# A change to a kernel

A Trainium2 kernel in raw Bass. Each change is traced through the code before it is run; then its result is given, and at the end why.

## The inputs

From the reference program:

~~~python
D_MODEL = 1024
BATCH = 1
SEQ = 512
DEPTH = 2
S5_WIDTH = D_MODEL // 2
S5_GROUP_CH = 16
S5_GROUPS = S5_WIDTH // S5_GROUP_CH
S5_STATE = 64
LRU_WIDTH = D_MODEL // 2
LRU_BLOCKS = 8
LRU_BLOCK_DIM = LRU_WIDTH // LRU_BLOCKS
CONV_WIDTH = 4
RG_C = 8.0
EVEN_IN = S5_WIDTH + 2 * LRU_WIDTH
EVEN_OUT = S5_WIDTH + LRU_WIDTH
MLA_HEADS = 8
Q_LORA = 384
KV_LORA = 256
NOPE_DIM = 128
ROPE_DIM = 64
V_DIM = 128
QK_DIM = NOPE_DIM + ROPE_DIM
MLA_IN = Q_LORA + KV_LORA + ROPE_DIM
ROPE_THETA = 10000.0
Q_BLOCK = 128
N_GROUPS = 8
EXPERTS_PER_GROUP = 8
N_EXPERTS = N_GROUPS * EXPERTS_PER_GROUP
TOP_K = 2
D_EXPERT = 256
MOE_BLOCK = 128
N_EVEN = (DEPTH + 1) // 2
N_ODD = DEPTH // 2
RMS_EPS = 1e-6
NEG_INF = -1e30
kernel_name = "hybrid_s5_rglru_mla_hmoe"
~~~

The reference program's inputs, by name, type and shape:

~~~text
x: float32 [1, 512, 1024]
positions: int32 [1, 512]
ev_norm: float32 [1, 1024]
ev_w_in: float32 [1, 1024, 1536]
s5_lambda_re: float32 [1, 32, 64]
s5_lambda_im: float32 [1, 32, 64]
s5_log_dt: float32 [1, 32]
s5_b_re: float32 [1, 32, 64, 16]
s5_b_im: float32 [1, 32, 64, 16]
s5_c_re: float32 [1, 32, 16, 64]
s5_c_im: float32 [1, 32, 16, 64]
s5_d: float32 [1, 32, 16]
s5_glu_w: float32 [1, 512, 512]
s5_glu_b: float32 [1, 512]
lru_conv_w: float32 [1, 4, 512]
lru_conv_b: float32 [1, 512]
lru_wa: float32 [1, 8, 64, 64]
lru_ba: float32 [1, 512]
lru_wi: float32 [1, 8, 64, 64]
lru_bi: float32 [1, 512]
lru_lambda: float32 [1, 512]
ev_w_out: float32 [1, 1024, 1024]
od_norm: float32 [1, 1024]
mla_w_in: float32 [1, 1024, 704]
mla_cq_norm: float32 [1, 384]
mla_ckv_norm: float32 [1, 256]
mla_w_uq: float32 [1, 384, 1536]
mla_w_ukv: float32 [1, 256, 2048]
mla_q_norm: float32 [1, 192]
mla_k_norm: float32 [1, 192]
mla_w_o: float32 [1, 1024, 1024]
ffn_norm: float32 [2, 1024]
moe_w_group: float32 [2, 1024, 8]
moe_b_group: float32 [2, 8]
moe_w_expert: float32 [2, 1024, 64]
moe_b_expert: float32 [2, 64]
moe_w1: float32 [2, 64, 1024, 256]
moe_w3: float32 [2, 64, 1024, 256]
moe_w2: float32 [2, 64, 256, 1024]
~~~

## The kernel

This version passes the check below. Parts that the changes do not touch are left out, as marked.

~~~python
import math
import concourse.bass as bass
from concourse import mybir
from contextlib import ExitStack
import numpy as np
F32 = mybir.dt.float32
I32 = mybir.dt.int32
ALU = mybir.AluOpType
ACT = mybir.ActivationFunctionType
AX = mybir.AxisListType
P = 128
D = 1024
T = 512
TC = T // P
KC = D // P
# ... lines 16 to 21 left out
QL, KVL, NOPE, ROPE, VD = 384, 256, 128, 64, 128
# ... lines 23 to 25 left out
NG, EG = 8, 8
NE = NG * EG
DE = 256
FC = DE // P
CAP = 32
ROWS = 4 * CAP
# ... lines 32 to 52 left out
NP = len(ORDER)
NBLK = NP
TIMES = [(p, r) for p, b in enumerate(ORDER) for _, _, r in strips(b)]
WHEN = {r: t for t, (p, r) in enumerate(TIMES)}
PASS_AT = [p for p, r in TIMES]
# ... lines 58 to 61 left out
def shape_constants():
# ... lines 63 to 70 left out
    c[:, C_LATE + STATIC:C_LATE + NE] = 1.0
    c[:, C_ROW:C_ROW + NE] = -256.0
    c[:, C_ROW:C_ROW + 4] = -32.0 * np.arange(4)
    c[:, C_ROW + 4:C_ROW + 6] = (384.0, 352.0)
    c[:, C_WIDE + STATIC:C_WIDE + NE] = 1.0
# ... lines 76 to 80 left out
        np.float32(10000.0), np.arange(0, ROPE, 2, dtype=np.float32) / np.float32(ROPE), dtype=np.float32)
    return c
def hybrid_decoder(nc, a, out):
    ctx = ExitStack()
    with ctx:
        def sb(name, shape, dt=F32):
            return ctx.enter_context(nc.sbuf_tensor(name, shape, dt))
        def sem(name):
            return ctx.enter_context(nc.semaphore(name))
        ring = [sb(f"ring{b}", [P, 3, KC * DE]) for b in range(RING)]
        x = sb("x", [P, TC, D])
        rega = sb("region_a", [P, TC * D])
        regb = sb("region_b", [P, KC * T])
        wbuf = sb("wbuf", [P, 2 * KC * 512])
        gain = sb("gain", [P, D])
# ... lines 96 to 100 left out
        elist = sb("elist", [1, NE], I32)
        ovi = sb("ovi", [1, OVMAX + 2], I32)
        ps = ctx.enter_context(nc.psum_tensor("ps", [P, 8, 512], F32))
# ... lines 104 to 119 left out
        hT = regb[:, :].rearrange("p (k t) -> p k t", k=KC)
        hrow = [nc.dram_tensor(f"hrow{l}", [T, D], F32, kind="Internal").ap() for l in range(2)]
# ... lines 122 to 150 left out
        V, S, G, TE = nc.vector, nc.scalar, nc.gpsimd, nc.tensor
# ... lines 152 to 159 left out
        def norm_sums(n):
            for c in range(TC):
# ... lines 162 to 164 left out
                S.activation(root[:, c:c + 1], ssq[:, c:c + 1], ACT.Sqrt, bias=eps, scale=1.0 / D)\
# ... lines 166 to 171 left out
        def norm_rows(n, c):
# ... lines 173 to 176 left out
            V.scalar_tensor_tensor(h[:, c, :], x[:, c, :], rstd[:, c:c + 1], gain[:, :],
# ... lines 178 to 234 left out
        b0 = [gain[:, i * 512:(i + 1) * 512].rearrange("p (s n) -> p s n", s=NS5) for i in range(2)]
# ... lines 236 to 248 left out
        gT = regb[:, 0:2048].rearrange("p (m t) -> p m t", m=MT)
        glu = regb[:, 2048:4096].rearrange("p (k n) -> p k n", k=MT)
# ... lines 251 to 293 left out
        wout = [w.rearrange("p (k n) -> p k n", k=KC) for w in (wbuf[:, 0:4096], regb[:, :])]
# ... lines 295 to 497 left out
        def toep_out(q, bank):
            S.wait_ge(s_s5p, TT + q + 1)
            src = ps[:, bank, :].rearrange("p (s n) -> p s n", s=4)
            for i in range(LC):
                r = slice(32 * i, 32 * i + 32)
                S.activation(toep[r, 4 * q:4 * q + 4, 32 * i:P], src[r, :, 32 * i:P], ACT.Copy)\
# ... lines 504 to 739 left out
        wukv = regb[:, :].rearrange("p (k n) -> p k n", k=2)
# ... lines 741 to 769 left out
        ropea, ropek, ropes, ropec = [gain[:, i * 128:(i + 1) * 128]
                                      .rearrange("p (c d) -> p c d", c=TC) for i in range(4)]
        qcc, qss, qcs, qsc = [gain[:, 512 + i * 128:640 + i * 128].rearrange("p (c d) -> p c d", c=TC) for i in range(4)]
        krot = gain[:, 0:256].rearrange("p (c d) -> p c d", c=TC)
# ... lines 774 to 780 left out
        s_win, s_wuq, s_ukv = sem("s_win"), sem("s_wuq"), sem("s_ukv")
# ... lines 782 to 801 left out
        UBANK = (4, 5, 6, 7, 0, 1, 2, 3)
# ... lines 803 to 814 left out
        def odd_tensor():
# ... lines 816 to 827 left out
            for u, (kind, c, n) in enumerate(UNITS):
# ... lines 829 to 848 left out
                else:
# ... lines 850 to 855 left out
                    for j in range(4):
                        if n < 2:
                            src = qi[c % 2][:, 4 * n + j, 0:NOPE]
                        elif n in (3, 4):
                            src = ki[c % 2][:, 4 * (n - 3) + j, :]
                        else:
                            src = rp[c % 2][:, 8 * (n // 3) + 2 * j:8 * (n // 3) + 2 * j + 2, :]\
                                .rearrange("p h d -> p (h d)")
                        last = TE.transpose(bank[:, j * P:(j + 1) * P], src, ident)
# ... lines 865 to 934 left out
        def odd_scalar():
# ... lines 936 to 967 left out
            for u, (kind, c, n) in enumerate(UNITS):
                bank = ps[:, UBANK[u % 8], :]
                S.wait_ge(s_q, u + 1)
                if kind == "q":
# ... lines 972 to 980 left out
                    continue
                if kind == "kv":
# ... lines 983 to 992 left out
                    continue
                src = bank.rearrange("p (h t) -> p h t", h=4)
                cc = slice(c * P, (c + 1) * P)
                if n < 2:
                    S.activation(qTn[:, 4 * n:4 * n + 4, cc], src, ACT.Copy, scale=gnq).then_inc(s_qa, 1)
                elif n in (3, 4):
                    S.activation(kTn[:, 4 * (n - 3):4 * (n - 3) + 4, cc], src, ACT.Copy, scale=gnk).then_inc(s_qa, 1)
                else:
                    S.activation((qTr, kTr)[n // 3][:, :, cc], src, ACT.Copy).then_inc(s_qa, 1)
# ... lines 1002 to 1023 left out
        def odd_vector():
# ... lines 1025 to 1060 left out
            def key_copies(c):
                if c >= 2:
                    V.wait_ge(s_q, unit("t", c - 2, 5) + 1)
                for n in range(4):
                    u = unit("kv", c, n)
                    V.wait_ge(s_q, u + 1)
                    src = ps[:, UBANK[u % 8], :].rearrange("p (h d) -> p h d", h=2)
                    V.tensor_copy(ki[c % 2][:, 2 * n:2 * n + 2, :], src[:, :, 0:NOPE]).then_inc(s_qv, 1)
# ... lines 1069 to 1089 left out
            def rotation(c, part):
                q_, p_ = qi[c % 2], rp[c % 2]
                def turn(t):
                    return t[:, c:c + 1, :].to_broadcast([P, H, half])
                t1, t2 = q_[:, :, NOPE:NOPE + half], q_[:, :, NOPE + half:QK]
                f1, f2 = p_[:, 0:8, 0:half], p_[:, 0:8, half:ROPE]
                if part == 0:
                    V.tensor_tensor(rt[0], t2, turn(qss), ALU.mult)
                    V.tensor_tensor(rt[1], t1, turn(qcs), ALU.mult)
                    V.tensor_tensor(f1, t1, turn(qcc), ALU.mult)
                else:
                    tt(f2, t2, turn(qsc), ALU.mult)
# ... lines 1102 to 1144 left out
                    b = m % 3
                    V.wait_ge(s_ex, m + 1)
                    vlink(V.reciprocal(ri[:, b:b + 1], rs[:, b:b + 1]))
                    nk = (HEADS[m][0] + 1) * P
                    V.tensor_scalar(pr[m % 6][:, 0:nk], pr[m % 6][:, 0:nk], ri[:, b:b + 1], None, ALU.mult)\
                        .then_inc(s_pn, 1)
                if n >= 8 and n % 2 == 0:
                    g = (n - 8) // 2
                    V.wait_ge(s_o, 2 * g + 2)
                    c, p = PAIRS[g]
                    V.tensor_copy(oT[:, 2 * p:2 * p + 2, c * P:(c + 1) * P],
                                  ps[:, 6 + g % 2, 0:256].rearrange("p (h t) -> p h t", h=2)).then_inc(s_oe, 1)
            outproj_vector(1)
        s_ang0 = sem("s_ang0")
        rwb = sb("rwb", [P, KC, 72])
        rbias = sb("rbias", [P, 72])
        R, R2 = scr[:, 0:1024], scr[:, 1024:2048]
        t8e = R2[:, 192:224].rearrange("p (c g) -> p c g", c=TC)
        s8 = R2[:, 224:256].rearrange("p (c g) -> p c g", c=TC)
        j8 = R2[:, 256:320].rearrange("p (j c e) -> p j c e", j=2, c=TC)
        u8 = R2[:, 320:352].rearrange("p (c e) -> p c e", c=TC)
        oh = R2[:, 352:384].rearrange("p (c g) -> p c g", c=TC)
        t8 = R2[:, 384:416].rearrange("p (c g) -> p c g", c=TC)
        eg = R2[:, 416:448].rearrange("p (c g) -> p c g", c=TC)
        o1 = R2[:, 448:480].rearrange("p (c g) -> p c g", c=TC)
        o2 = R2[:, 480:512].rearrange("p (c g) -> p c g", c=TC)
        o12 = R2[:, 448:512].rearrange("p (j c e) -> p j c e", j=2, c=TC)
        e1, e2, e3 = R2[:, 0:64], R2[:, 64:128], R2[:, 128:192]
        mm = R2[:, 512:768].rearrange("p (c e) -> p c e", c=TC)
        wk = R2[:, 768:1024].rearrange("p (c e) -> p c e", c=TC)
        eqt = scr[0:NE, 2432:2432 + NE]
        ovb, ovs = scr[:, 2048:2112], scr[:, 2112:2176]
        turn_of, wide = scr[:, 2176:2240], scr[:, 2240:2304]
        cnts = scr[:, 2304:2368]
        tokf, gatef = scr[:, 2368:2368 + NBLK], scr[:, 2400:2400 + NBLK]
        hid = scr[:, 2432:2432 + DE]
        hidT = scr[:, 2688:2688 + FC * ROWS].rearrange("p (f s) -> p f s", f=FC)
        ovw = R2[0:1, :].rearrange("p (i e) -> p i e", i=16)
        gmx, v1, v2, pg, g12, tm, vd = small(4), small(4), small(4), small(4), small(8), small(4), small(4)
        rk8, code8, wide8, over8, far8, dest8, blk8 = (small(8) for _ in range(7))
        ov8, ovd = small(8), small(8)
        rk4 = scr[:, 2688:2704].rearrange("p (c e) -> p c e", c=TC)
        hn, ecol = small(1), small(1)
        ovf = small(OVMAX + 2)
        xtr = regb[:, 0:KC * ROWS].rearrange("p (k s) -> p k s", k=KC)
# ... lines 1190 to 1196 stand in the diff
        XR = 2 * CAP
        xhot = R[:, 0:TC * XR].rearrange("p (c s) -> p c s", c=TC)
        xhotg = R[:, 256:256 + TC * XR].rearrange("p (c s) -> p c s", c=TC)
        xxtr = R[:, 512:1024].rearrange("p (k s) -> p k s", k=KC)
        xback = R2[0:XR, 0:512].rearrange("p (c t) -> p c t", c=TC)
        xtmp = R2[:, 512:768].rearrange("p (c s) -> p c s", c=TC)
        xtmp2 = R2[:, 768:1024].rearrange("p (c s) -> p c s", c=TC)
        xhid = R2[0:XR, 512:768]
        xhidT = R2[:, 768:768 + FC * XR].rearrange("p (f s) -> p f s", f=FC)
        xyo = regb[0:XR, 3072:4096]
        w13 = [ring[b][:, 0:2, :] for b in range(RING)]
# ... lines 1208 to 1219 stand in the diff
            return max(u for u in range(t) if UP_SLOT[u] == UP_SLOT[t])
        def strip_slots(q):
            return [(slice(at, at + n), WHEN[r]) for at, n, r in strips(ORDER[q])]
        s_rw = sem("s_rw")
        s_lg = sem("s_lg")
        s_gu = sem("s_gu")
        s_re = sem("s_re")
        s_rt = sem("s_rt")
        s_rc = sem("s_rc")
        s_hst = sem("s_hst")
        s_oh0, s_fr, s_fre = sem("s_oh0"), sem("s_fr"), sem("s_fre")
        s_hot, s_tab, s_dst = sem("s_hot"), sem("s_tab"), sem("s_dst")
        s_ec, s_er, s_el = sem("s_ec"), sem("s_er"), sem("s_el")
        s_xi = [sem(f"s_xi{j}") for j in range(2)]
        s_xtp, s_xte = sem("s_xtp"), sem("s_xte")
        s_up, s_si, s_ac = sem("s_up"), sem("s_si"), sem("s_ac")
        s_ht, s_hte = sem("s_ht"), sem("s_hte")
        s_sel = sem("s_sel")
        s_dn, s_ye = sem("s_dn"), sem("s_ye")
        s_cb, s_ca = sem("s_cb"), sem("s_ca")
        s_wl = [[sem(f"s_wl{l}{nh}") for nh in range(2)] for l in range(2)]
        s_yl = [[sem(f"s_yl{l}{nh}") for nh in range(2)] for l in range(2)]
        s_ov = sem("s_ov")
        s_ow = [sem(f"s_ow{l}") for l in range(2)]
        s_ostep = [sem(f"s_ostep{l}") for l in range(2)]
# ... lines 1245 to 1250 stand in the diff
                TE.matmul(ps[:, 7, :], ident, tcount, start=True, stop=True)
        def route_tensor(l):
            n = 1 + 2 * l
            norm_transposes(n, 0)
            norm_transposes(n, 1)
            norm_transposes(n, 2)
            TE.wait_ge(s_rw, 48 * l + 48)
            lg = ps[:, 0, 0:TC * 72].rearrange("p (c n) -> p c n", c=TC)
            def logits(c):
                TE.wait_ge(s_eva, TC * n + c + 1)
                TE.wait_ge(s_evv, TC * n + c + 1)
                if c == 0:
                    TE.matmul(lg, ident, rbias[:, None, :].to_broadcast([P, TC, 72]), start=True, stop=False)
                for k in range(KC):
                    last = TE.matmul(lg[:, c, :], hT[:, k, c * P:(c + 1) * P], rwb[:, k, :],
                                     start=False, stop=c == TC - 1 and k == KC - 1)
                return last
            logits(0)
            logits(1)
            norm_transposes(n, 3)
            logits(2)
            logits(3).then_inc(s_lg, 1)
            keep_clock(5)
            TE.wait_ge(s_rt, l + 1)
            rk = ps[:, 4, 0:TC * NE]
            TE.matmul(rk, tri, mm[:, :, :], start=True, stop=False)
            for b in range(TC - 1):
                last = TE.matmul(rk[:, (b + 1) * NE:TC * NE], ones, mm[:, b:b + 1, :].to_broadcast([P, TC - 1 - b, NE]),
                                 start=False, stop=b == TC - 2)
            last.then_inc(s_rc, 1)
            for b in range(TC):
                last = TE.matmul(ps[:, 5, 0:NE], ones, mm[:, b, :], start=b == 0, stop=b == TC - 1)
            last.then_inc(s_rc, 1)
            for nh in range(2):
                for c in range(TC):
                    TE.wait_ge(s_oh0, TC * l + c + 1)
                    last = TE.matmul(ps[:, 2 + nh, :], oh0[:, c, :], h[:, c, nh * 512:(nh + 1) * 512],
                                     start=c == 0, stop=c == TC - 1)
                last.then_inc(s_fr, 1)
            TE.wait_ge(s_ec, l + 1)
            TE.matmul(ps[0:1, 7, 0:NE], ecol[0:NE, :], ident[0:NE, 0:NE], start=True, stop=True).then_inc(s_er, 1)
        def places_tensor(l):
            TE.wait_ge(s_hot, l + 1)
            for j in range(8):
                last = TE.matmul(ps[:, 3, 0:2 * NBLK], hot_s[:, j, :], hot_v[:, j, :, :], start=j == 0, stop=j == 7)
# ... lines 1296 to 1302 left out
        def of_choice(out, src):
            ohb = oh[:, :, :, None].to_broadcast([P, TC, NG, EG])
            tt(wk[:, :, :].rearrange("p c (g e) -> p c g e", g=NG), src, ohb, ALU.mult)
# ... lines 1306 to 1310 left out
        def route_vector(l):
            lg = ps[:, 0, 0:TC * 72].rearrange("p (c n) -> p c n", c=TC)
            V.wait_ge(s_lg, l + 1)
# ... lines 1314 to 1330 left out
            rk = ps[:, 4, 0:TC * NE].rearrange("p (c e) -> p c e", c=TC)
            V.wait_ge(s_rc, 2 * l + 1)
            vlink(V.tensor_copy(rk4, rk[:, :, 0:4]))
            for c in range(TC):
                oc = oh0[:, c, :].rearrange("p (e s) -> p e s", e=4)
                tt(oc, tcount[:, None, 0:CAP].to_broadcast([P, 4, CAP]),
                   rk4[:, c, :][:, :, None].to_broadcast([P, 4, CAP]), ALU.is_equal)
                V.tensor_tensor(oc, oc, mm[:, c, 0:4][:, :, None].to_broadcast([P, 4, CAP]), ALU.mult).then_inc(s_oh0, 1)
            of_choice(rk8, rk.rearrange("p c (g e) -> p c g e", g=NG))
            V.wait_ge(s_rc, 2 * l + 2)
            vlink(V.tensor_copy(cnts, ps[:, 5, 0:NE]))
            turns(l)
            expert_list(l)
            places(l)
        def turns(l):
            late, row, two = (con[:, i:i + NE] for i in (C_LATE, C_ROW, C_WIDE))
            stt(e1, cnts, CAP + 0.5, late, ALU.is_gt, ALU.mult)
            vlink(V.tensor_tensor_scan(e2, ones[:, 0:NE], e1, 0.0, ALU.mult, ALU.add))
            ts(hn, e2[:, NE - 1:NE], -(STATIC - 1.0), ALU.add)
            stt(e3, e2, 2.0, tcount[:, 0:NE], ALU.mult, ALU.subtract)
            stt(e3, e3, hn, e1, ALU.subtract, ALU.mult)
            stt(e1, e2, e2[:, NE - 1:NE], late, ALU.subtract, ALU.mult)
            tt(e3, e3, e1, ALU.subtract)
            tt(turn_of, e3, tcount[:, 0:NE], ALU.add)
            stt(wide, turn_of, STATIC + HEAVY - 0.5, two, ALU.is_lt, ALU.mult)
            ts(e1, turn_of, float(STATIC + HEAVY), ALU.min, 32.0, ALU.mult)
            stt(e1, turn_of, 32.0, e1, ALU.mult, ALU.add)
            ts(e2, turn_of, STATIC + HEAVY - 0.5, ALU.is_gt, 64.0, ALU.mult)
            tt(e1, e1, e2, ALU.add)
            tt(e1, e1, row, ALU.add)
            stt(e1, wide, 8192.0, e1, ALU.mult, ALU.add)
        def places(l):
            of_choice(code8, by_expert(e1))
            V.wait_ge(s_er, l + 1)
            V.tensor_copy(elist[:, :], ps[0:1, 7, 0:NE]).then_inc(s_el, 1)
            gates(l)
            ts(wide8, code8, 8191.5, ALU.is_gt)
            stt(over8, wide8, -float(CAP), rk8, ALU.mult, ALU.add)
            ts(far8, over8, CAP - 0.5, ALU.is_gt, FAR, ALU.mult)
            stt(dest8, wide8, -8192.0, code8, ALU.mult, ALU.add)
            tt(dest8, dest8, rk8, ALU.add)
            tt(dest8, dest8, far8, ALU.add)
            ts(blk8, dest8, 1.0 / ROWS, ALU.mult, -(ROWS - 1) / (2.0 * ROWS), ALU.add)
            ts(blk8, blk8, ROUND, ALU.add)
            ts(blk8, blk8, -ROUND, ALU.add)
            stt(dest8, blk8, -float(ROWS), dest8, ALU.mult, ALU.add)
            tt(hot_b, tcount[:, None, 0:NBLK].to_broadcast([P, 8, NBLK]),
# ... lines 1378 to 1383 stand in the diff
            V.wait_ge(s_re, 2 * l + 2)
            vlink(V.reduce_sum(pg, t8e, AX.X))
            vlink(V.reciprocal(pg, pg))
            ts(v2, v1, 1.0, ALU.add)
            vlink(V.reciprocal(v2, v2))
            tt(g12[:, 0:4], pg, v2, ALU.mult)
            tt(g12[:, 4:8], g12[:, 0:4], v1, ALU.mult)
        def expert_list(l):
            ts(eqt, turn_of[0:NE, :], con[0:NE, C_PIX:C_PIX + 1], ALU.is_equal)
            tt(eqt, eqt, tcount[0:NE, 0:NE], ALU.mult)
            V.reduce_sum(ecol[0:NE, :], eqt, AX.X).then_inc(s_ec, 1)
        def index_vector(l):
            V.wait_ge(s_tab, l + 1)
            V.tensor_scalar(blkidx[:, :], ps[:, 3, 0:NBLK], float(NOROW), None, ALU.add).then_inc(s_dst, 1)
        def tables_vector(l):
            ts(tokf, ps[:, 3, 0:NBLK], float(NOROW), ALU.add)
            vlink(V.tensor_copy(gatef, ps[:, 3, NBLK:2 * NBLK]))
        def pick(n):
            q = n % NP
            b = ORDER[q]
            if q:
                V.wait_ge(s_cb, 8 * n)
            V.tensor_scalar(back.rearrange("p c t -> p (c t)"), tcount, tokf[:, b:b + 1], gatef[:, b:b + 1],
                            ALU.is_equal, ALU.mult).then_inc(s_sel, 1)
        def extra_places(l):
            ts(ovb, cnts, 1.0 / CAP, ALU.mult, -(CAP + 1) / (2.0 * CAP), ALU.add)
            ts(ovb, ovb, ROUND, ALU.add)
            ts(ovb, ovb, -ROUND, ALU.add)
            tt(ovb, ovb, wide, ALU.subtract)
            ts(ovb, ovb, 0.0, ALU.max)
            vlink(V.tensor_tensor_scan(ovs, ones[:, 0:NE], ovb, 0.0, ALU.mult, ALU.add))
            tt(ovb, ovs, ovb, ALU.subtract)
            of_choice(ov8, by_expert(ovb))
            stt(ov8, ov8, float(CAP), over8, ALU.mult, ALU.add)
            stt(ovd, ov8, -float(CAP), far8, ALU.add, ALU.add)
            ts(ovd, ovd, -FAR, ALU.add)
        def extra_counts(l):
            for i in range(2):
                tt(ovw[:, :, :], ovs[0:1, None, :].to_broadcast([1, 16, NE]),
                   con[0:1, C_I + 16 * i:C_I + 16 * (i + 1)][:, :, None].to_broadcast([1, 16, NE]), ALU.is_le)
                vlink(V.reduce_sum(ovf[0:1, 16 * i:16 * (i + 1)], ovw[:, :, :], AX.X))
            ts(ovf[0:1, 0:32], ovf[0:1, 0:32], float(NE - 1), ALU.min)
            ts(ovf[0:1, 32:33], ovs[0:1, NE - 1:NE], 0.5, ALU.mult, 0.25, ALU.add)
            ts(ovf[0:1, 32:33], ovf[0:1, 32:33], ROUND, ALU.add)
            ts(ovf[0:1, 32:33], ovf[0:1, 32:33], -ROUND, ALU.add)
            vlink(V.tensor_copy(ovi[0:1, :], ovf[0:1, :]))
            V.nop().then_inc(s_ov, 1)
        def route_scalar(l):
# ... lines 1432 to 1434 left out
            for nh in range(2):
                S.wait_ge(s_fr, 2 * l + nh + 1)
                S.activation(xin[0][:, nh * 512:(nh + 1) * 512], ps[:, 2 + nh, :], ACT.Copy).then_inc(s_fre, 1)
# ... lines 1438 to 1443 left out
        def hid_block(v, f):
            return v.rearrange("p (q f) -> p f q", f=FC)[:, f, :]
        SUMS = (3, 4, 6, 7)
        DIRECT = (NP - 3, NP - 2)
        def gather(n):
            l, q = n // NP, n % NP
            if q > 1:
                G.wait_ge(s_xtp, 2 * (n - 1))
            b = ORDER[q]
            G.indirect_dma_start(xin[q % 2], None, hrow[l], bass.IndirectOffsetOnAxis(ap=blkidx[:, b:b + 1], axis=0),
                                 bounds_check=T - 1, oob_is_err=False).then_inc(s_xi[q % 2], 16)
        def moe_gpsimd(l):
            G.wait_ge(s_root, TC * (2 * l + 2))
            glink(G.memset(xin[1], 0.0))
            G.wait_ge(s_hst, 64 * l + 64)
            G.wait_ge(s_dst, l + 1)
            for q in range(1, NP):
                gather(NP * l + q)
        def te_rows(n):
            l, q = n // NP, n % NP
            if q:
                TE.wait_ge(s_xi[q % 2], 16 * ((NP - 1 + q % 2) // 2 * l + (q + 1) // 2))
                TE.wait_ge(s_xte, 2 * n)
            else:
                TE.wait_ge(s_fre, 2 * l + 2)
            for k in range(KC):
                last = TE.transpose(ps[:, k // 4, (k % 4) * ROWS:(k % 4 + 1) * ROWS], xin_block(q % 2, k), ident)
                if k % 4 == 3:
                    last.then_inc(s_xtp, 1)
        def te_up(n):
            l, q = n // NP, n % NP
            TE.wait_ge(s_xte, 2 * n + (2 if q else 1))
            for r, t in strip_slots(q):
                TE.wait_ge(s_w13[UP_SLOT[t]], 32 * up_turn(l, t))
            if q:
                TE.wait_ge(s_ac, n)
            for k in range(KC):
                if k == 4:
                    TE.wait_ge(s_xte, 2 * n + 2)
                for r, t in strip_slots(q):
                    last = TE.matmul(ps[r, 2, :], xtr[:, k, r], up_weights(UP_SLOT[t], k),
                                     start=k == 0, stop=k == KC - 1)
            last.then_inc(s_up, 1)
        def te_hidden(n):
            TE.wait_ge(s_ac, n + 1)
            if n:
                TE.wait_ge(s_hte, n)
            for f in range(FC):
                last = TE.transpose(ps[:, 5, f * ROWS:(f + 1) * ROWS], hid_block(hid, f), ident)
            last.then_inc(s_ht, 1)
        def te_down(n):
            l, q = n // NP, n % NP
# ... lines 1496 to 1511 stand in the diff
            TE.wait_ge(s_ye, 2 * (n - n // NP) + 2)
            TE.wait_ge(s_sel, n + 1)
            for i in range(8):
                if 8 * n + i > 3:
                    TE.wait_ge(s_ca, 8 * n + i - 3)
                TE.matmul(ps[:, SUMS[i % 4], :], back[:, i // 2, :], yo[:, (i % 2) * 512:(i % 2 + 1) * 512],
                          start=True, stop=True).then_inc(s_cb, 1)
        LAST = (3, 4, 0, 1, 2, 5, 6, 7)
        def te_combine_last(l):
            n = NP * l + NP - 1
            TE.wait_ge(s_sel, n + 1)
            for nh in range(2):
                TE.wait_ge(s_yl[l][nh], 1)
                for c in range(TC):
                    TE.matmul(ps[:, LAST[4 * nh + c], :], back[:, c, :], yo[:, nh * 512:(nh + 1) * 512],
                              start=True, stop=True).then_inc(s_cb, 1)
        def moe_tensor(l):
            te_rows(NP * l)
            for q in range(NP):
                n = NP * l + q
                te_up(n)
                if q == 0:
                    places_tensor(l)
                if 0 < q < NP - 1:
                    if q - 1 not in DIRECT:
                        te_combine(n - 1)
                    te_rows(n + 1)
                te_hidden(n)
                te_down(n)
                if q == 0:
                    te_rows(n + 1)
                if q in DIRECT:
                    te_combine(n)
                if q == NP - 1:
                    te_combine_last(l)
                if q == NP - 2:
                    extra_tensor(l, overflow(TE, l))
        def moe_scalar(l):
            def rows(n):
                if n % NP == 0:
                    S.wait_ge(s_xtp, 2 * n + 1)
                    if n:
                        S.wait_ge(s_up, n)
                    S.activation(xtr[:, 0:4, :].rearrange("p k s -> p (k s)"), ps[:, 0, :], ACT.Copy).then_inc(s_xte, 1)
                S.wait_ge(s_xtp, 2 * n + 2)
# ... lines 1557 to 1564 left out
            def yout(n):
                S.wait_ge(s_dn, 2 * n + 2)
# ... lines 1567 to 1585 left out
        def moe_vector(l):
            def rows(n):
                V.wait_ge(s_xtp, 2 * n + 1)
# ... lines 1589 to 1594 left out
            def hidden(n):
                V.wait_ge(s_ht, n + 1)
                if n:
                    V.wait_ge(s_dn, 2 * n)
                V.tensor_copy(hidT.rearrange("p f s -> p (f s)"), ps[:, 5, 0:FC * ROWS]).then_inc(s_hte, 1)
            def yout(n):
                V.wait_ge(s_dn, 2 * n + 1)
# ... lines 1602 to 1612 left out
                n = NP * l + NP - 1
                V.wait_ge(s_ca, 8 * n)
                for i in range(8):
                    V.wait_ge(s_cb, 8 * n + i + 1)
                    xs = x[:, i % 4, (i // 4) * 512:(i // 4 + 1) * 512]
                    V.tensor_tensor(xs, ps[:, LAST[i], :], xs, ALU.add).then_inc(s_ca, 1)
            for q in range(NP):
                n = NP * l + q
                gated(n)
                if q == 0:
                    index_vector(l)
                if 0 < q < NP - 1:
                    if q - 1 not in DIRECT:
                        all_added(n - 1)
                    rows(n + 1)
                hidden(n)
                if q == 0:
                    tables_vector(l)
                yout(n)
                if q == 0:
                    rows(n + 1)
                pick(n)
                if q == 0:
                    extra_places(l)
                if q == 1:
                    extra_counts(l)
                if q in DIRECT:
                    all_added(n)
                if q == NP - 1:
                    last_added()
                if q == NP - 2:
                    extra_vector(l, overflow(V, l))
            if l == 0:
                raw_vector()
                raw_rates()
        def up_weights_load(b, w, e, s):
            for n, name in enumerate(("moe_w1", "moe_w3")):
                src = a[name][w][bass.ds(e, 1), :, :].rearrange("a (p k) f -> p (a k f)", k=KC)
                nc.sync.dma_start(w13[b][:, n, :], src).then_inc(s, 16)
        def down_weights_load(b, w, e, s):
            src = a["moe_w2"][w][bass.ds(e, 1), :, :].rearrange("a (p k) f -> p (a k f)", k=FC)
            nc.sync.dma_start(w2[b], src).then_inc(s, 16)
        def down_half_load(b, w, e, nh, s):
            src = a["moe_w2"][w][bass.ds(e, 1), :, nh * 512:(nh + 1) * 512].rearrange("a (p k) f -> p (a k) f", k=FC)
            nc.sync.dma_start(w2[b].rearrange("p (k f) -> p k f", k=FC)[:, :, nh * 512:(nh + 1) * 512], src).then_inc(s, 16)
# ... lines 1658 to 1664 stand in the diff
            def up_weights_of(q):
                todo = []
                for t in range(STATIC, NE):
                    if PASS_AT[t] == q:
                        r = TIMES[t][1]
                        e = SP.value_load(elist[0:1, r:r + 1], min_val=0, max_val=NE - 1)
                        todo.append((t, e))
                for t, e in todo:
                    if t == 6:
                        SP.wait_ge(s_fr, 2 * l + 2)
                        SP.wait_ge(s_hst, 64 * l + 64)
# ... lines 1676 to 1681 stand in the diff
            for q in range(1, NP):
                n = NP * l + q
# ... lines 1684 to 1698 stand in the diff
        def overflow(eng, l):
            eng.wait_ge(s_ov, l + 1)
            return eng.value_load(ovi[0:1, 32:33], min_val=0, max_val=OVPAIR)
        def extra_blocks(eng, l, nov, body):
            n = NP * l + NP - 2
            with eng.If(0 < nov):
                if eng is TE:
                    eng.wait_ge(s_xte, 2 * n + 4)
                    eng.wait_ge(s_ca, 8 * n + 8)
                    eng.wait_ge(s_hb[l], 16)
                with eng.Fori(0, OVPAIR) as i:
                    with eng.If(i < nov):
                        body(i)
        def extra_tensor(l, nov):
            st = s_ostep[l]
            def body(i):
                TE.wait_ge(st, STEPS * i + OG)
                TE.sem_inc(s_gate4, 1)
                for c in range(TC):
                    TE.transpose(ps[0:XR, 4, c * P:(c + 1) * P], xhotg[:, c, :], ident)
                for k in range(KC):
                    for c in range(TC):
                        last = TE.matmul(ps[:, k // 4, (k % 4) * ROWS:(k % 4) * ROWS + XR], h_block(c, k), xhot[:, c, :],
                                         start=k % 4 == 0 and c == 0, stop=k % 4 == 3 and c == TC - 1)
                last.then_inc(st, 1)
                TE.wait_ge(st, STEPS * i + OX)
                TE.sem_inc(s_gate4, 1)
                TE.wait_ge(s_ow[l], 96 * (i + 1))
                TE.sem_inc(s_gate4, 1)
                for k in range(KC):
                    for g in range(2):
                        r = slice(CAP * g, CAP * (g + 1))
                        last = TE.matmul(ps[r, 2, :], xxtr[:, k, r], up_weights(2 + g, k),
                                         start=k == 0, stop=k == KC - 1)
                last.then_inc(st, 1)
                TE.wait_ge(st, STEPS * i + OAC)
                TE.sem_inc(s_gate4, 1)
                for f in range(FC):
                    last = TE.transpose(ps[:, 5, f * XR:(f + 1) * XR], hid_block(xhid, f), ident[0:XR, 0:XR])
                last.then_inc(st, 1)
                TE.wait_ge(st, STEPS * i + OHE)
                TE.sem_inc(s_gate4, 1)
                for nh in range(2):
                    for f in range(FC):
                        for g in range(2):
                            r = slice(CAP * g, CAP * (g + 1))
                            at = f * D + nh * 512
                            last = TE.matmul(ps[r, 6 + nh, :], xhidT[:, f, r], w2[4 + g][:, at:at + 512],
                                             start=f == 0, stop=f == FC - 1)
                last.then_inc(st, 1)
                for c in range(TC):
                    TE.wait_ge(st, STEPS * i + OYE + 2 * c)
                    TE.sem_inc(s_gate4, 1)
                    for nh in range(2):
                        last = TE.matmul(ps[:, 6 + nh, :], xback[:, c, :], xyo[:, nh * 512:(nh + 1) * 512],
                                         start=True, stop=True)
                    last.then_inc(st, 1)
                TE.wait_ge(st, STEPS * i + STEPS)
                TE.sem_inc(s_gate4, 1)
            extra_blocks(TE, l, nov, body)
        def extra_scalar(l, nov):
            st = s_ostep[l]
            def body(i):
                S.wait_ge(st, STEPS * i + OUP)
                S.activation(xhid, ps[0:XR, 2, 0:DE], ACT.Silu).then_inc(st, 1)
            extra_blocks(S, l, nov, body)
        def extra_vector(l, nov):
            st = s_ostep[l]
            def body(i):
                tc4 = tcount[:, None, 0:XR].to_broadcast([P, TC, XR])
                def each(v, j):
                    return v[:, TC * j:TC * (j + 1)][:, :, None].to_broadcast([P, TC, XR])
                xlink(l, V.tensor_tensor(xhot, tc4, each(ovd, 0), ALU.is_equal), i, 0)
                xlink(l, V.tensor_tensor(xtmp, tc4, each(ovd, 1), ALU.is_equal), i, 1)
                xlink(l, V.tensor_tensor(xhotg, xhot, each(g12, 0), ALU.mult), i, 2)
                xlink(l, V.tensor_tensor(xtmp2, xtmp, each(g12, 1), ALU.mult), i, 3)
                xlink(l, V.tensor_tensor(xhotg, xhotg, xtmp2, ALU.add), i, 4)
                xlink(l, V.tensor_tensor(xhot, xhot, xtmp, ALU.add), i, 5)
                xlink(l, V.tensor_scalar(ovd, ovd, -float(XR), None, ALU.add), i, 6)
                V.nop().then_inc(st, 1)
                V.wait_ge(st, STEPS * i + OT)
                for b in range(2):
                    V.tensor_copy(xxtr[:, 4 * b:4 * b + 4, :],
                                  ps[:, b, :].rearrange("p (k s) -> p k s", k=4)[:, :, 0:XR])
                V.tensor_copy(xback.rearrange("p c t -> p (c t)"), ps[0:XR, 4, :]).then_inc(st, 1)
                V.wait_ge(st, STEPS * i + OSI)
                V.tensor_tensor(xhid, xhid, ps[0:XR, 2, DE:2 * DE], ALU.mult).then_inc(st, 1)
                V.wait_ge(st, STEPS * i + OHT)
                V.tensor_copy(xhidT.rearrange("p f s -> p (f s)"), ps[:, 5, 0:FC * XR]).then_inc(st, 1)
                V.wait_ge(st, STEPS * i + ODN)
                V.tensor_copy(xyo, ps[0:XR, 6:8, :].rearrange("p b n -> p (b n)")).then_inc(st, 1)
                for c in range(TC):
                    V.wait_ge(st, STEPS * i + OYE + 2 * c + 1)
                    V.tensor_tensor(x[:, c, :], ps[:, 6:8, :].rearrange("p b n -> p (b n)"), x[:, c, :], ALU.add)\
                        .then_inc(st, 1)
            extra_blocks(V, l, nov, body)
        s_xl = [sem(f"s_xl{l}") for l in range(2)]
        def xlink(l, ins, i, at):
            ins.then_inc(s_xl[l], 1)
            V.wait_ge(s_xl[l], 7 * i + at + 1)
        def extra_sync(l):
            SP = nc.sync
            nov = overflow(SP, l)
            with SP.If(0 < nov):
                SP.wait_ge(s_dn, 2 * (NP * l + NP - 2) + 2)
                SP.dma_start(h, hrow[l].rearrange("(c p) d -> p c d", p=P)).then_inc(s_hb[l], 16)
                with SP.Fori(0, OVPAIR) as i:
                    with SP.If(i < nov):
                        for g in range(2):
                            e = SP.value_load(ovi[0:1, bass.ds(2 * i + g, 1)], min_val=0, max_val=NE - 1)
                            up_weights_load(2 + g, l, e, s_ow[l])
                            down_weights_load(4 + g, l, e, s_ow[l])
                        SP.wait_ge(s_ostep[l], STEPS * (i + 1))
                        SP.sem_inc(s_gate, 1)
        NPAR = 2
        block = ctx.enter_context(nc.Block())
        @block.sync
        def _(sp):
            for c in range(TC):
                sp.dma_start(x[:, c, :], a["x"][c * P:(c + 1) * P, :]).then_inc(s_x[c], 16)
                if c == 0:
                    sp.dma_start(con[:, 0:P], a["p_const"][:, 0:P]).then_inc(s_id, 16)
            wv = a["ev_w_in"].rearrange("(p k) n -> p k n", k=KC)
            sp.dma_start(wcol[0], wv[:, :, 0:512]).then_inc(s_ev_x[0], 16)
            sp.dma_start(con[:, P:C_END], a["p_const"][:, P:C_END]).then_inc(s_con, 16)
            sp.dma_start(wcol[1], wv[:, :, 512:1024]).then_inc(s_ev_x[1], 16)
            sp.wait_ge(s_s5p, LC)
            sp.dma_start(wcol[0], wv[:, :, 1024:1536]).then_inc(s_ev_x[2], 16)
            wo = a["ev_w_out"].rearrange("(k p) n -> p k n", p=P)
            sp.wait_ge(s_pj, 2 * MT)
            sp.dma_start(glu, a["p_glu_w"]).then_inc(s_gw, 16)
            sp.wait_ge(s_cy, MT)
            for n in range(2):
                sp.dma_start(wout0[n], wo[:, :, n * 512:(n + 1) * 512]).then_inc(s_wb[n], 16)
            sp.wait_ge(s_yb, MT)
            for e in range(4):
                up_load(0, e)
            for e in range(4):
                down_load(0, e)
            sp.wait_ge(s_op, 8)
            up_load(0, 4)
            up_load(0, 5)
            down_load(0, 4)
            down_load(0, 5)
            moe_sync(0)
            extra_sync(0)
            wv = a["mla_w_in"].rearrange("(p k) n -> p k n", k=KC)
            sp.wait_ge(s_dn, 2 * (NP - 1))
            sp.dma_start(win[0], wv[:, :, 0:HW]).then_inc(s_win, 16)
            sp.dma_start(win[1], wv[:, :, HW:2 * HW]).then_inc(s_win, 16)
            sp.wait_ge(s_up, NP)
            sp.dma_start(wuq, a["mla_w_uq"].rearrange("(k p) n -> p k n", p=P)).then_inc(s_wuq, 16)
            sp.wait_ge(s_c, TC)
            sp.dma_start(wukv, a["mla_w_ukv"].rearrange("(k p) n -> p k n", p=P)).then_inc(s_ukv, 16)
            sp.wait_ge(s_q, unit("q", TC - 1, 2) + 1)
            wo = a["mla_w_o"].rearrange("(k p) n -> p k n", p=P)
            for n in range(2):
                sp.dma_start(wout[n], wo[:, :, n * 512:(n + 1) * 512]).then_inc(s_wb[n], 16)
            sp.wait_ge(s_sc, H * TC)
            for e in range(3):
                up_load(1, e)
# ... lines 1860 to 1872 left out
        def _(g):
            def row_gain(n):
                if n:
                    g.wait_ge(s_h, TC * RANK[n])
                g.dma_start(gain[:, :], a["p_norms"][n:n + 1, :].to_broadcast([P, D])).then_inc(s_gain, 16)
            def router(l):
                src = a["moe_w_group"][l].rearrange("(p k) n -> p k n", k=KC)
                g.dma_start(rwb[:, :, 0:8], src).then_inc(s_rw, 16)
                src = a["moe_w_expert"][l].rearrange("(p k) n -> p k n", k=KC)
                g.dma_start(rwb[:, :, 8:72], src).then_inc(s_rw, 16)
# ... lines 1883 to 1961 left out
def kernel(**inputs):
# ... lines 1963 to 1971 left out
    arr = {
        "x": g["x"].reshape(T, D),
# ... lines 1974 to 1977 left out
        "moe_w1": g["moe_w1"], "moe_w3": g["moe_w3"], "moe_w2": g["moe_w2"],
# ... lines 1979 to 2002 left out
    out = nc.dram_tensor("out_0", (T, D), F32, kind="ExternalOutput").ap()
    hybrid_decoder(nc, aps, out)
    r = _run(nc, [arrays], core_ids=[0])
    return r.results[0]["out_0"].reshape(1, T, D)
~~~

## The check

Each version is built for the chip and then run in the instruction-level simulator with its race detector on. The run must end, and the outputs must be finite and agree with the reference within bounds. A version can fail by a data race, a semaphore race, a deadlock, NaN or inf, wrong values, a read of memory that it has not written, or a refusal by the build. The simulator fills memory that was never written with NaN and refuses most reads of bytes that still belong to an earlier tile.

## Change 1, to the kernel above

~~~diff
--- before.py
+++ after.py
@@ -1190,7 +1190,7 @@
         xin = [regb[:, 1024:2048], R]
         back = regb[:, 2048:2560].rearrange("p (c t) -> p c t", c=TC)
         yo = regb[:, 3072:4096]
-        hot_s = regb[:, 2048:3072].rearrange("p (j s) -> p j s", j=8)
+        hot_s = regb[:, 1024:2048].rearrange("p (j s) -> p j s", j=8)
         oh0 = regb[:, 3072:3584].rearrange("p (c s) -> p c s", c=TC)
         hot_b = regb[:, 3584:3584 + 8 * NBLK].rearrange("p (j b) -> p j b", j=8)
         hot_v = regb[:, 3744:3744 + 16 * NBLK].rearrange("p (j i b) -> p j i b", j=8, i=2)
@@ -1208,12 +1208,21 @@
         w13 += [v.rearrange("p (a n) -> p a n", a=2) for v in (wbuf[:, 0:4096], extra[:, :], rega[:, :])]
         w2 = [ring[b][:, 2, :] for b in range(RING)] + [wbuf[:, 4096:6144], wbuf[:, 6144:8192]]
         SLOTS = len(w2)
-        TURNS = [len(range(b, NE - 4, SLOTS)) for b in range(SLOTS)]
         UP_LAST = 56
+        DOWN_SLOT = [t if t < 6 else SLOTS if t == 6 else (t - (t < UP_LAST)) % SLOTS for t in range(NE)]
+        DOWN_TURNS = [DOWN_SLOT[:NE - 4].count(b) for b in range(SLOTS)]
+        rwf = rwb[:, :, :].rearrange("p k n -> p (k n)")
+        seventh = [[gain[:, 0:512], gain[:, 512:1024]], [regb[:, 2560:3072], rwf[:, 0:512]]]
         UP_SLOT = [t % 7 if t < UP_LAST else (t - UP_LAST) % 6 for t in range(NE)]
         UP_TURNS = [UP_SLOT.count(b) for b in range(7)]
         def turn(l, t):
-            return TURNS[t % SLOTS] * l + t // SLOTS + 1
+            return DOWN_TURNS[DOWN_SLOT[t]] * l + DOWN_SLOT[:t + 1].count(DOWN_SLOT[t])
+        def down_before(t):
+            return max(u for u in range(t) if DOWN_SLOT[u] == DOWN_SLOT[t])
+        def down_block(t, f, nh):
+            if t == 6:
+                return seventh[f][nh]
+            return w2[DOWN_SLOT[t]][:, f * D + nh * 512:f * D + nh * 512 + 512]
         def up_turn(l, t):
             return UP_TURNS[UP_SLOT[t]] * l + UP_SLOT[:t + 1].count(UP_SLOT[t])
         def up_before(t):
@@ -1245,6 +1254,7 @@
         s_w13 = [sem(f"s_w13{b}") for b in range(SLOTS + 1)]
         s_hb = [sem(f"s_hb{l}") for l in range(2)]
         s_w2 = [sem(f"s_w2{b}") for b in range(SLOTS)]
+        s_w27 = sem("s_w27")
         s_gate, s_gate4 = sem("s_gate"), sem("s_gate4")
         def keep_clock(n):
             for _ in range(n):
@@ -1378,6 +1388,7 @@
                blk8[:, :, None].to_broadcast([P, 8, NBLK]), ALU.is_equal)
             tt(hot_v[:, :, 0, :], hot_b, con[:, C_ID8:C_ID8 + 8][:, :, None].to_broadcast([P, 8, NBLK]), ALU.mult)
             tt(hot_v[:, :, 1, :], hot_b, g12[:, :, None].to_broadcast([P, 8, NBLK]), ALU.mult)
+            V.wait_ge(s_xtp, 2 * NP * l + 2)
             V.tensor_tensor(hot_s, tcount[:, None, 0:ROWS].to_broadcast([P, 8, ROWS]),
                             dest8[:, :, None].to_broadcast([P, 8, ROWS]), ALU.is_equal).then_inc(s_hot, 1)
         def gates(l):
@@ -1496,16 +1507,18 @@
             TE.wait_ge(s_hte, n + 1)
             if q < NP - 1:
                 for r, t in strip_slots(q):
-                    TE.wait_ge(s_w2[t % SLOTS], 16 * turn(l, t))
+                    if t == 6:
+                        TE.wait_ge(s_w27, 48 * (l + 1))
+                    else:
+                        TE.wait_ge(s_w2[DOWN_SLOT[t]], 16 * turn(l, t))
             if n:
                 TE.wait_ge(s_ca, 8 * n)
             for nh in range(2):
                 if q == NP - 1:
                     TE.wait_ge(s_wl[l][nh], 64)
                 for f in range(FC):
-                    at = f * D + nh * 512
                     for r, t in strip_slots(q):
-                        last = TE.matmul(ps[r, 6 + nh, :], hidT[:, f, r], w2[t % SLOTS][:, at:at + 512],
+                        last = TE.matmul(ps[r, 6 + nh, :], hidT[:, f, r], down_block(t, f, nh),
                                          start=f == 0, stop=f == FC - 1)
                 last.then_inc(s_dn, 1)
         def te_combine(n):
@@ -1658,7 +1671,14 @@
         def up_load(l, e):
             up_weights_load(UP_SLOT[e], l, e, s_w13[UP_SLOT[e]])
         def down_load(l, e):
-            down_weights_load(e % SLOTS, l, e, s_w2[e % SLOTS])
+            down_weights_load(DOWN_SLOT[e], l, e, s_w2[DOWN_SLOT[e]])
+        def seventh_load(l, e):
+            SP = nc.sync
+            src = a["moe_w2"][l][bass.ds(e, 1), :, :].rearrange("a (p k) f -> p (a k) f", k=FC)
+            SP.wait_ge(s_lg, l + 1)
+            SP.dma_start(gain[:, :], src[:, 0, :]).then_inc(s_w27, 16)
+            SP.dma_start(seventh[1][0], src[:, 1, 0:512]).then_inc(s_w27, 16)
+            SP.dma_start(seventh[1][1], src[:, 1, 512:1024]).then_inc(s_w27, 16)
         def moe_sync(l):
             SP = nc.sync
             SP.wait_ge(s_el, l + 1)
@@ -1676,6 +1696,8 @@
                     else:
                         SP.wait_ge(s_up, NP * l + PASS_AT[up_before(t)] + 1)
                     up_weights_load(UP_SLOT[t], l, e, s_w13[UP_SLOT[t]])
+                    if t == 6:
+                        seventh_load(l, e)
                 return todo
             second = up_weights_of(1)
             third = up_weights_of(2)
@@ -1684,15 +1706,17 @@
                 todo = second if q == 1 else third if q == 2 else up_weights_of(q)
                 if q < NP - 1:
                     for t, e in todo:
-                        SP.wait_ge(s_dn, 2 * (NP * l + PASS_AT[t - SLOTS]) + 2)
-                        down_weights_load(t % SLOTS, l, e, s_w2[t % SLOTS])
+                        if t == 6:
+                            continue
+                        SP.wait_ge(s_dn, 2 * (NP * l + PASS_AT[down_before(t)]) + 2)
+                        down_weights_load(DOWN_SLOT[t], l, e, s_w2[DOWN_SLOT[t]])
                 else:
                     SP.wait_ge(s_dn, 2 * (n - 1))
                     for nh in range(2):
                         for i, (t, e) in enumerate(todo):
                             if i == 2 and nh == 0:
                                 SP.wait_ge(s_dn, 2 * n)
-                            down_half_load(t % SLOTS, l, e, nh, s_wl[l][nh])
+                            down_half_load(DOWN_SLOT[t], l, e, nh, s_wl[l][nh])
         OG, OT, OX, OUP, OSI, OAC, OHT, OHE, ODN, OYE = range(1, 11)
         STEPS = 18
         OVPAIR = (OVMAX + 1) // 2
~~~

### Trace

1. The diff, hunk by hunk.
 - `hot_s` moves from `regb[:, 2048:3072]` to `regb[:, 1024:2048]`, the bytes of `xin[0]`.
 - Down slots get a table: `DOWN_SLOT`, `DOWN_TURNS`, `down_before`, `down_block`. Turn 6 gets its own store `seventh`: `gain` (1024 floats), `regb[:, 2560:3072]` and 512 floats of `rwb`.
 - New semaphore `s_w27`.
 - Vector waits for `s_xtp` at `2*NP*l+2` before writing `hot_s`.
 - `te_down` waits for `s_w27` on turn 6 and reads `down_block`.
 - `down_load` uses the table. `seventh_load` issues three SP DMAs after `s_lg`, called after turn 6's up load.
 - `moe_sync` skips turn 6 among the down loads, waits on `down_before(t)`, and uses the table for the half loads.

2. Sizes. `w2` holds RING slots plus two. The preloads of experts 0 to 5 and the use `w2[4 + g]` fit SLOTS = 6. `rwb` is [128, 8, 72], so 576 floats per partition, and `rwf[:, 0:512]` stays inside. Each `seventh` block is [128, 512], the width of one bank. No SBUF is added.

3. Does `hot_s` overwrite `xin[0]` too early? Scalar writes `xin[0]` and raises `s_fre`. `te_rows(NP*l)` waits `TE.wait_ge(s_fre, 2 * l + 2)`, makes eight transposes, and increments `s_xtp` at k = 3 and k = 7. After call n the count is 2(n+1), which for n = NP*l is 2*NP*l+2. The new Vector wait is that value, so every read of `xin[0]` in pass 0 has completed. Scalar's write is ordered before it through `s_fre` and `s_xtp`.

4. Does that wait close a cycle? Vector has by then raised `s_oh0`, `s_ec` and `s_el`, and `gates(l)` stands before the wait as well. Tensor needs `s_oh0` and `s_ec` to leave `route_tensor`. Its last matmul there raises `s_er`, and `te_rows` follows. `te_rows` needs only `s_fre`, from Scalar after `s_fr`. Nothing printed on that path needs `s_hot`. `places_tensor`, which needs `s_hot`, comes after `te_up(NP*l)`. That `te_up` takes both `s_xte` counts from Scalar, since Scalar's `rows` covers the first half when `n % NP == 0` and Vector calls `rows` only from n+1 on. No cycle is visible.

5. Who writes 1024:2048 next? Gather q = 2 goes to `xin[0]`. `moe_gpsimd` first waits `G.wait_ge(s_dst, l + 1)`. Vector raises `s_dst` after `s_tab`, which follows the `places_tensor` matmuls that read `hot_s`. The gather is ordered after those reads. `back` at 2048:2560 no longer overlaps `hot_s`.

6. The slot table by hand. t = 0..5 take slots 0..5; t = 7 takes 0, 8 takes 1, 12 takes 5, 13 takes 0; 54 takes 5, 55 takes 0. From 56 the subtraction stops: 56 to 2, 57 to 3, 58 to 4, 59 to 5, 60 to 0, 61 to 1, 62 to 2, 63 to 3. Slot 1 is skipped at the seam, and its previous user is 50. `down_before` gives 7→0, 13→7, 56→51, 59→54, so each reload waits on the slot's true last reader.

7. Do the counts agree? `turn(l, t)` is the slot's number of loads among turns 0..59 times l, plus its own ordinal. Slot 0 at l = 0 has t = 0 as 1, t = 7 as 2, t = 13 as 3. Turns 60..63 signal `s_wl` and are excluded by `[:NE - 4]`. Turn 6 has table value 6, so `DOWN_TURNS` needs no entry, because `te_down` tests t == 6 before calling `turn`. The preloads of layer 1's first down slots are left out; `down_load` maps through the table if they call it.

8. Do the shorter distances hang SP? Turns 56..59 wait on 51..54. With four turns in each of the last three passes these are passes NP-4 or NP-3 against NP-2. Completing those downs needs no load that SP issues later: the up loads and down loads of their passes precede in program order. No cycle.

9. The half loads. Slots 0 and 1 are written after `s_dn` reaches 2*(n-1), meaning pass NP-3 is done. Their last users are 55 and 50; 55 belongs to NP-3. Slots 2 and 3, last used by 56 and 57, are loaded after the wait on 2*n, with pass NP-2 done. This closes. The extra blocks use slots 4 and 5 of `w2`, which the last four do not touch.

10. Is the data laid out right for turn 6? The source rearranges rows as `(p k)`, so k = 0 is row 2p. The ordinary load puts k = 0 at columns 0..1023 and k = 1 at 1024..2047, read as `f * D + nh * 512`. `seventh[0]` is the two halves of `gain`, filled by `src[:, 0, :]`; `seventh[1]` takes the halves of k = 1. Values match. Three DMAs add 48, and the wait is 48*(l+1). The Trainium skill's DMA page warns that a partial count on a shared semaphore proves nothing; here only the total is awaited, so all three have landed.

11. Are the three stores free when loaded? `s_lg` follows `logits(3)`, the last reader of `rwb` and `hT`. The logits needed every transpose of norm n, hence every `norm_rows` that read `gain`. The gain and router DMAs were awaited before those reads. In `regb[:, 2560:3072]` the former tenant `hot_s` has gone; `xtr`, `xin[0]`, `back`, `yo`, `xyo`, `oh0`, `hot_b` and `hot_v` all lie outside. `keep_clock` reads `ident` and `tcount` only.

12. Are they free until read? `regb` is next rewritten by the following norm's `hT`, behind the MoE adds. On GpSimd the next writers of `gain` and `rwb` are `row_gain(3)` and `router(1)`. `row_gain` guards itself only with `s_h`, satisfied before `seventh_load`. If either were issued before `moe_gpsimd(0)`, it would race with SP's DMA or with Tensor's reads. The calls are in left-out lines, so this is not settled by print.

13. If those calls follow `moe_gpsimd(0)`, the last gather has waited for `s_xtp` at 2*(NP-2), after `te_rows(NP-3)`. Matmuls complete in program order by the Trainium skill's TensorE page, so the early pass that reads turn 6 is finished. For turn 6's weights that placement is safe without a further wait. In layer 1 the same stores are loaded after the second `s_lg`, and rope's use of `gain` is over by norm 3's load.

14. Remaining names. `s_w27` differs from `s_w20` to `s_w25`. `rwf` flattens a contiguous tensor. The `ds(e, 1)` source is built as in `down_half_load`, then indexed in k. SP DMAs to SBUF without a cast are legal.

15. Weighing. The printed lines show no fault. The riskiest new access is the DMA into `gain` and `rwb` while turn 6's weights must survive: its start is closed by `SP.wait_ge(s_lg, l + 1)` and its arrival by `TE.wait_ge(s_w27, 48 * (l + 1))`. The remaining risk is a data race with an early gain or router prefetch in unseen lines. The forecast is a pass.

Verdict before the run: it passes the check (chance of passing: 71 in 100).

### Result

The version passed the check.

## Why change 1 passed

A near version failed with a data race:

~~~text
RaceCondition: Single-core race (core 0)
WRITE(wbuf) without proper synchronization with prior op WRITE(wbuf) that updates s_wl00 to 16, but this WRITE only waited on s_wl00 >= 0. Both are SDMA packets (numbered per (queue, engine) ring, over the whole run, in the order their producers registered them): prior is packets on HWDGE queue of SP (qSPDynamicHW) engines 0,1,2,3,4,5,6,7,8,9,10,11,12,13,14,15 (#202 on engine 0); current is packets on HWDGE queue of SP (qSPDynamicHW) engines 0,1,2,3,4,5,6,7,8,9,10,11,12,13,14,15 (#211 on engine 0): same ring (engine 0), but no packet from #202 up to (not including) #211 carries DMB or WB, and  [cut]
[cut]
~~~

From that version to this one:

~~~diff
--- before.py
+++ after.py
@@ -1209,9 +1209,9 @@
         w2 = [ring[b][:, 2, :] for b in range(RING)] + [wbuf[:, 4096:6144], wbuf[:, 6144:8192]]
         SLOTS = len(w2)
-        DOWN_SLOT = [t if t < 6 else SLOTS if t == 6 else (t - 1) % SLOTS for t in range(NE)]
+        UP_LAST = 56
+        DOWN_SLOT = [t if t < 6 else SLOTS if t == 6 else (t - (t < UP_LAST)) % SLOTS for t in range(NE)]
         DOWN_TURNS = [DOWN_SLOT[:NE - 4].count(b) for b in range(SLOTS)]
         rwf = rwb[:, :, :].rearrange("p k n -> p (k n)")
         seventh = [[gain[:, 0:512], gain[:, 512:1024]], [regb[:, 2560:3072], rwf[:, 0:512]]]
-        UP_LAST = 56
         UP_SLOT = [t % 7 if t < UP_LAST else (t - UP_LAST) % 6 for t in range(NE)]
         UP_TURNS = [UP_SLOT.count(b) for b in range(7)]
@@ -1768,5 +1768,5 @@
                             r = slice(CAP * g, CAP * (g + 1))
                             at = f * D + nh * 512
-                            last = TE.matmul(ps[r, 6 + nh, :], xhidT[:, f, r], w2[3 + g][:, at:at + 512],
+                            last = TE.matmul(ps[r, 6 + nh, :], xhidT[:, f, r], w2[4 + g][:, at:at + 512],
                                              start=f == 0, stop=f == FC - 1)
                 last.then_inc(st, 1)
@@ -1832,5 +1832,5 @@
                             e = SP.value_load(ovi[0:1, bass.ds(2 * i + g, 1)], min_val=0, max_val=NE - 1)
                             up_weights_load(2 + g, l, e, s_ow[l])
-                            down_weights_load(3 + g, l, e, s_ow[l])
+                            down_weights_load(4 + g, l, e, s_ow[l])
                         SP.wait_ge(s_ostep[l], STEPS * (i + 1))
                         SP.sem_inc(s_gate, 1)
~~~

The easiest place to break is where the last four down projections land. Their half loads signal only `s_wl[l][nh]`. SP then goes on to layer 1's weights behind `sp.wait_ge(s_dn, 2 * (NP - 1))` and `sp.wait_ge(s_up, NP)`. Neither proves that a last half load has landed or that the last down has read it.

The line that keeps this right is `(t - (t < UP_LAST)) % SLOTS`. From t = 56 the subtraction stops, so 60 to 63 take slots 0 to 3, all `ring`. This is the old `t % SLOTS` placement, which protected the kernel before the change.

The near version used `(t - 1) % SLOTS`, giving 5, 0, 1, 2. Slot 5 is `wbuf[:, 6144:8192]`. Turn 60 is the first half load, which fits the message: the prior WRITE(wbuf) updates `s_wl00` to 16, and a later SP WRITE(wbuf) waited on `s_wl00 >= 0`. The later write is likely a `win` or `wuq` load; their buffers are left out and the message is cut.

The deciding rule is in the message and the Trainium skill's DMA page: two DMA writes to the same bytes are not ordered by sharing one queue, and here the completion semaphore of the first had to be awaited before the second.

On a chip. No chip run of this version is shown, and a pass in the simulator leaves that open.

The trace in hindsight. The forecast was right. Steps 6 and 9 came closest: they place 60 to 63 in slots 0, 1, 2, 3 and check the slots' earlier readers and the extra blocks. The trace never asked who writes `wbuf` after the last pass, so the near version's fault went unexamined. Steps 12 and 13 rested on the left-out placement of `row_gain(3)` and `router(1)`. The pass settles, for the simulator and this input, that no race was reported there. It also supports the new `s_xtp` wait of steps 3 and 4.

To carry over. When a change renumbers weight slots, work out which physical buffer the last turns get, and check each later writer of that buffer for a wait covering their load and last read, in the next layer too.
